# A change to a kernel

A Trainium2 kernel in raw Bass. Each change is traced through the code before it is run; then its result is given, and at the end why.

## The inputs

From the reference program:

~~~python
D_MODEL = 1024
BATCH = 1
SEQ = 256
DEPTH = 2
HEAD_DIM = 64
NA_HEADS = 8
DIFF_HEADS = 4
GQA_Q_HEADS = 8
GQA_KV_HEADS = 2
BRANCH_WIDTH = 512
N_BRANCHES = 3
D_FF = 2816
GRID_W = 64
NA_WIN_ROWS = 8
NA_WIN_COLS = 16
WINDOW = 128
BLOCK = 128
T5_BUCKETS = 32
T5_MAX_DIST = 128
T5_HEADS = DIFF_HEADS + GQA_Q_HEADS
NEG_INF = -1e30
EPS = 1e-6
PROJ_SPLITS = (
    NA_HEADS * HEAD_DIM, NA_HEADS * HEAD_DIM, NA_HEADS * HEAD_DIM,
    DIFF_HEADS * 2 * HEAD_DIM, DIFF_HEADS * 2 * HEAD_DIM, DIFF_HEADS * 2 * HEAD_DIM,
    GQA_Q_HEADS * HEAD_DIM, GQA_KV_HEADS * HEAD_DIM, GQA_KV_HEADS * HEAD_DIM,
)
W_IN_COLS = sum(PROJ_SPLITS)
PROJ_OFFSETS = tuple(sum(PROJ_SPLITS[:i + 1]) for i in range(len(PROJ_SPLITS) - 1))
CHUNK = 64
N_MEM = 256
N_A_LAYERS = DEPTH // 2
N_B_LAYERS = DEPTH - N_A_LAYERS
MAIN_WIDTH = 3 * D_MODEL // 4
MEM_WIDTH = D_MODEL // 4
MIX_WIDTH = MAIN_WIDTH + MEM_WIDTH
HG_HEAD_DIM = 128
HG_HEADS = MAIN_WIDTH // HG_HEAD_DIM
MEM_HEADS = 4
def setup_inputs(seed=0):
    out = dict(first_inputs(seed))
    for name, value in second_inputs(seed + 1).items():
        if name != "x":
            out[name + "_2"] = value
    return out
def setup_inputs(seed=0):
    import zlib
    import numpy as np
    out = dict(_drawn_inputs(seed))
    spreads = {}
    factors = {'b_gate': 8.0,
     'na_rpb': 3.627,
     'diff_subln_g': 3.693,
     'gqa_sink': 8.0,
     'ffn1_norm_2': 4.724,
     'mix_norm_2': 3.891,
     'mem_norm_2': 8.0,
     'mem_q_gain_2': 8.0,
     'mem_k_gain_2': 8.0,
     'hgrn_o_gain_2': 5.566,
     'fox_q_gain_2': 25.037,
     'kv_norm_2': 8.0,
     'fox_f_bias_2': 5.952,
     'fox_k_gain_2': 21.96,
     'ffn2_norm_2': 5.561}
    for name, (base, spread) in spreads.items():
        noise = np.random.default_rng([zlib.crc32(name.encode()), seed]).standard_normal(out[name].shape)
        drawn = base * np.exp(spread * noise) if base else spread * noise
        out[name] = __import__('jax').numpy.asarray(drawn.astype(out[name].dtype))
    for name, factor in factors.items():
        out[name] = (out[name] * factor).astype(out[name].dtype)
    return out
~~~

## The kernel

This version passes the check below. Parts that the changes do not touch are left out, as marked.

~~~python
import math
from contextlib import ExitStack
import numpy as np
import concourse.bass as bass
from concourse import mybir
F32 = mybir.dt.float32
F32R = mybir.dt.float32r
ALU = mybir.AluOpType
ACT = mybir.ActivationFunctionType
AX_X = mybir.AxisListType.X
P = 128
D_MODEL = 1024
SEQ = 256
DEPTH = 2
D_FF = 2816
KT = D_MODEL // P
# ... lines 17 to 23 left out
RING = 4
# ... lines 25 to 76 left out
        self.fill = [0] * 8
# ... lines 78 to 91 left out
def mixed_transformer(nc, A, C, out):
# ... lines 93 to 109 left out
             ("stats",), ("normed",), ("fox",), ("out", 3, R_FFN2 + KT),
             ("stats",), ("normed",), ("ffn", 7, None), ("store",)]
    SLOTS = {"start": 4, "ffn": FFN_SLOTS, "mix": 27, "branch": 6, "out": 4, "hgrn": 13, "kv": 7, "fox": 7}
    TOTAL = sum(SLOTS.get(p[0], 0) for p in PLAN)
    MIX_UNITS = ([("na", j, j * P) for j in range(4)] + [("diff", 4 + j, (4 + j) * P) for j in range(4)]
                 + [("gqa", 8 + j, 8 * P + (j // 2) * HD) for j in range(4)])
    BATCHES = [MIX_UNITS[2 * b:2 * b + 2] for b in range(6)]
    LOGIT_SLOTS = {6 + 3 * b: b for b in range(7)}
    TURN_SLOTS = {8 + 3 * b: b for b in range(6)}
    LOGIT_BANKS = ((5, 6), (7, 4))
    VALUE_BANK = 4
    V_SLOTS = {15: 8}
    TOKEN_SLOTS = {4: 0, 5: 2, 10: 4, 11: 6}
    MEM_UNITS = [("mem", j, j * P) for j in range(2)]
    def turn_banks(b):
        return [(4, 5), (6, 7)] if BATCHES[b][0][0] != "diff" else [(4,), (5,)]
    def unit_banks(k):
        return ((4, 5), (6, 7))[k], ((3, 6), (3, 4))[k], (5, 3)[k]
# ... lines 128 to 133 stand in the diff
        j, i = (z - 1) // 6, (z - 1) % 6
        if z == 0:
            return [("turn", 0, 0)]
        before = [("sums", j - 1, 0)] if j else []
        if j == HEADS:
            return before + [LAST_NORM] if i == 0 else []
        if i == 0:
            return ([("cross", j - 1, 0)] if j else []) + [("decay", j, 0)]
        if i == 1:
            return [("norm", (j - 3) // 2, 0)] if j in (3, 5) else []
        if i == 2:
            return [("decay", j, 1)]
        if j == HEADS - 1:
            return {3: before + [("scores", j, (0,))], 4: [("scores", j, (1,)), ("cross", j, 0)], 5: []}[i]
        return {3: [], 4: [("turn", j + 1, 0)], 5: before + [("scores", j, (0, 1))]}[i]
    def sums_bank(hh):
        return 6 if hh == HEADS - 1 else 3
    def norm_bank(p):
        return 7 if p == HEADS // 2 - 1 else 3
    def hgrn_order(s):
        z = 4 * s - 12 if s > 3 else -1
        at_ = {p: [("head", z + p - 1)] for p in range(4)} if s > 3 else {p: [] for p in range(4)}
        if s == 3:
            at_ = {0: [("mid", 0)], 1: [("head", 0)], 2: [("mid", 1), ("end", 0)], 3: [("head", 1)]}
        elif s == 4:
            at_ = {0: [], 1: [("end", 1), ("head", 3)], 2: [("head", 4)], 3: [("end", 2), ("head", 5)]}
        elif s == 5:
            at_ = {0: [("head", 6), ("end", 3)], 1: [("head", 7)], 2: [("head", 8)], 3: [("head", 9)]}
        elif s > 5:
            at_ = {p: [("head", 4 * s - 14 + p)] for p in range(4)}
# ... lines 164 to 167 left out
    with ExitStack() as ctx:
# ... lines 169 to 173 left out
        sb("weights", [P, RING * SLOT + 8])
        raw = nc.alloc_sbuf_tensor_at("raw", [P, RING, SLOT], F32, offset=ring_base)
        wlo = nc.alloc_sbuf_tensor_at("wlo", [P, RING, SLOT], F32R, offset=ring_base)
        whi = sb("whi", [P, RING, SLOT], F32R)
# ... lines 178 to 274 left out
        ps = ctx.enter_context(nc.psum_tensor("ps", [P, 8, 512], F32))
        ident, blk, pre, one = (cst[:, c:c + P] for c in (C_ID, C_BLK, C_PRE, C_ONE))
        gain = lambda tile, row: cols[:, tile, row:row + 1]
        raw_in = [sem(f"raw_in{i}") for i in range(RING)]
        hi_done, lo_done = sem("hi_done"), sem("lo_done")
        slot_done = sem("slot_done")
        acc_copied = sem("acc_copied")
        summed = sem("summed")
# ... lines 283 to 294 left out
        drained = [sem(f"drained{i}") for i in range(8)]
# ... lines 296 to 319 left out
        dve_link = sem("dve_link")
# ... lines 321 to 364 left out
        def _(sp):
            n = Place()
            def load(g, r, src):
                if not isinstance(g, int) or g >= RING:
                    sp.wait_ge(slot_done, g - (RING - 1))
# ... lines 370 to 373 left out
            for kind, *arg in PLAN:
                if kind not in SLOTS:
                    continue
                if kind == "ffn":
                    w_gate, w_up, w_down = ffn_w[arg[0]]
                    def pair(i, j):
                        for m, w in enumerate((w_gate, w_up)):
                            load(n.g + 2 * i + m, (n.g + 2 * j + m) % RING, k_tiles(w)[:, :, bass.ds(i * SEQ, SEQ)])
                    ring_loop(sp, FT // 2, pair)
                    for s in range(FT // 2):
                        g = n.g + FT + s
                        load(g, g % RING, slot_sources("down", w_down, s))
                else:
                    for s in range(SLOTS[kind]):
                        load(n.g + s, (n.g + s) % RING, slot_sources(kind, arg[0] if arg else 0, s))
# ... lines 389 to 405 left out
        def _(pool):
# ... lines 407 to 431 left out
            for kind, *arg in PLAN:
                if kind == "mix":
                    l = arg[0]
                    for u, (what, j, _) in enumerate(MIX_UNITS):
                        for c in range(1 if what == "diff" else 2):
# ... lines 437 to 452 left out
                            else:
                                head = j - 4 if what == "diff" else 4 + 2 * (j - 8) + c
                                src = bass.AP(t5_tab.tensor, head * 512, [[1, P], [1, 3 * P]])
# ... lines 456 to 459 left out
                elif (kind, *arg[:1]) == ("ffn", 3):
                    pool.wait_ge(slot_done, n.g)
                    pool.dma_start(hcst[:, :], C[:, C_SEG:C_CAUS]).then_inc(hcst_in, 16)
                elif (kind, *arg[:1]) == ("ffn", 5):
                    pool.wait_ge(slot_done, n.g)
# ... lines 465 to 472 left out
        def _(pe):
# ... lines 474 to 494 left out
            def weights(g):
                pe.wait_ge(lo_done, g + 1)
            def acc_bank(e):
                if not isinstance(e, int) or e >= 2:
                    pe.wait_ge(summed, e - 1)
# ... lines 500 to 503 left out
            def product(dsts, r, cols_, rhs, first, last):
                for dst, col in zip(dsts, cols_):
                    upper(dst, r, col, rhs, first)
                for dst, col in zip(dsts, cols_):
                    ins = lower(dst, r, col, rhs, last)
                return ins
            def part(ks, gr, er, rhs, nts=(0, 1), ends=(0, KT - 1)):
                for k in ks:
                    last = product([ps[:, 2 * (er % 2) + nt, :] for nt in nts], gr % RING, [k * SEQ + nt * P for nt in nts],
                                   rhs[:, k, :], k == ends[0], k == ends[1])
                return last
            def narrow(ks, g, i, rhs, bank=None, ends=(0, KT - 1)):
                one_bank = bank is not None or i >= 2
                for k in ks:
                    for nt in range(2):
                        w = slice(k * SEQ + nt * P, k * SEQ + (nt + 1) * P)
                        dst = ps[:, i % 2 if bank is None else bank, nt * SEQ:(nt + 1) * SEQ] if one_bank else ps[:, 2 * i + nt, 0:SEQ]
                        first = k == ends[0] and (nt == 0 or not one_bank)
                        mm(dst, whi[:, g % RING, w], rhs[:, k, 0:SEQ], start=first, stop=False, skip_group_check=True)
                        mm(dst, whi[:, g % RING, w], rhs[:, k, SEQ:], start=False, stop=False, skip_group_check=True)
                        last = mm(dst, wlo[:, g % RING, w], rhs[:, k, 0:SEQ], start=False, stop=k == ends[1], skip_group_check=True)
                return last
            def token_slot(g, e, bank, src, hooks=None, waits=None):
                weights(g)
                acc_bank(e)
                for k in range(KT):
                    if waits:
                        waits(k)
                    w_hi, w_lo = (w[:, g % RING, k * SEQ:(k + 1) * SEQ] for w in (whi, wlo))
# ... lines 533 to 540 left out
                last.then_inc(slot_done, 1)
            def narrow_slot(g, e, i, rhs, hooks):
                weights(g)
# ... lines 544 to 548 left out
                last.then_inc(slot_done, 1)
            def narrow_duo(g, rhs, waits, first):
                weights(g)
                for k in range(first):
                    waits(k)
                    narrow((k,), g, 0, rhs)
                weights(g + 1)
                narrow(range(4), g + 1, 1, rhs)
                statistics()
                for k in range(first, KT):
                    waits(k)
                    last = narrow((k,), g, 0, rhs)
                last.then_inc(slot_done, 1)
                narrow(range(4, KT), g + 1, 1, rhs).then_inc(slot_done, 1)
            def slot(g, gr, e, er, rhs, nts=(0, 1), hooks=None, waits=None):
                weights(g)
                acc_bank(e)
                for k in range(KT):
                    if waits:
                        waits(k)
# ... lines 569 to 571 left out
                last.then_inc(slot_done, 1)
                if waits and stats_due:
                    statistics()
            def duo(g, e, rhs, waits, first, second=4, order=tuple(range(KT))):
                ends = (order[0], order[-1])
                weights(g)
                acc_bank(e)
                for k in order[:first]:
                    waits(k)
                    part((k,), g, e, rhs, ends=ends)
                weights(g + 1)
                acc_bank(e + 1)
                part(order[:second], g + 1, e + 1, rhs, ends=ends)
                for k in order[first:]:
                    waits(k)
                    last = part((k,), g, e, rhs, ends=ends)
                last.then_inc(slot_done, 1)
                if stats_due:
                    statistics()
                part(order[second:], g + 1, e + 1, rhs, ends=ends).then_inc(slot_done, 1)
# ... lines 592 to 606 left out
            def unit_steps(units, L, PT, queries, keys, values, ready):
                turned, value_fill = {}, {}
                u0 = n.u
                def mid(k):
                    if k < len(units):
                        ready(k)
# ... lines 613 to 650 left out
            for kind, *arg in PLAN:
                if kind == "start":
# ... lines 653 to 666 left out
                    for k in range(KT):
                        h_in(k)
                        for nt in range(2):
                            upper(ps[:, nt, :], 0, k * SEQ + nt * P, hm[:, 0, k, :], k == 0)
                    weights(0)
                    for k in range(KT):
                        for nt in range(2):
                            last = lower(ps[:, nt, :], 0, k * SEQ + nt * P, hm[:, 0, k, :], k == KT - 1)
                    last.then_inc(slot_done, 1)
# ... lines 676 to 698 left out
                    slot(2, 2, 2, 2, hm[:, 1], hooks={4: token_factors}, waits=h_in)
# ... lines 700 to 707 left out
                elif kind == "ffn":
                    duo(n.g, n.e, h, h_in, 6)
# ... lines 710 to 728 left out
                    def down(nt):
                        return ps[:, 2 * ((n.e + nt // 2) % 2) + nt % 2 if nt < 4 else nt, :]
                    for s in range(FT // 2):
                        weights(n.g + s)
                        r = (n.g + s) % RING
                        if s == 0:
                            for m in range(2):
                                pe.wait_ge(summed, n.e - 1 + m)
                                for k in range(4):
# ... lines 738 to 740 left out
                                    last = product([down(nt) for nt in nts], r, [k * 512 + nt * P for nt in nts], act[:, k, :],
                                                   k == 0, False)
                        elif s == 5:
                            pe.wait_ge(act_lo, FT // 2 * (n.f + 1))
                            for nt in range(0, KT, 2):
                                for b in range(4, 8):
                                    if nt == 4 and n.fill[b]:
                                        pe.wait_ge(drained[b], n.fill[b])
                                for kk in range(2):
                                    last = product([down(nt), down(nt + 1)], r,
                                                   [kk * D_MODEL + nt * P, kk * D_MODEL + (nt + 1) * P], act[:, 20 + kk, :],
                                                   nt >= 4 and kk == 0, nt < 4 and kk == 1)
                                if nt < 4:
                                    last.then_inc(down_done, 1)
                        elif s == 10:
                            for nt in (0, 2):
                                for kk in range(4):
                                    last = product([down(4 + nt), down(5 + nt)], r, [kk * 512 + nt * P, kk * 512 + (nt + 1) * P],
                                                   act[:, 16 + kk, :], False, kk == 3)
                                if nt == 0:
                                    last.then_inc(down_done, 1)
                        else:
                            for kk in range(4):
# ... lines 764 to 767 left out
                                for nt in (0, 2):
                                    last = product([down(b0 + nt), down(b0 + nt + 1)], r,
                                                   [kk * 512 + nt * P, kk * 512 + (nt + 1) * P], act[:, k, :], False, False)
                                if arg[0] == 6 and (s, kk) == (1, 1):
                                    gate_totals()
                        last.then_inc(slot_done, 1)
# ... lines 774 to 776 left out
                elif kind == "mix":
# ... lines 778 to 817 left out
                    for s in range(27):
# ... lines 819 to 828 left out
                        if s == 0:
                            duo(n.g, n.e, h, h_in, 6)
# ... lines 831 to 837 left out
                elif kind == "branch":
                    for s in range(6):
                        weights(n.g + s)
# ... lines 841 to 853 left out
                        y0 = 4 * (0, 2, 1)[s // 2]
                        for nt in range(4):
                            dst = ps[:, 2 * ((n.e + s) % 2) + nt // 2, (nt % 2) * SEQ:(nt % 2 + 1) * SEQ]
                            for k in range(4):
                                w = slice(k * 512 + nt * P, k * 512 + (nt + 1) * P)
                                r = (n.g + s) % RING
                                mm(dst, whi[:, r, w], ymix[:, y0 + k, 0:SEQ], start=k == 0, stop=False)
                                mm(dst, whi[:, r, w], ymix[:, y0 + k, SEQ:], start=False, stop=False)
                                last = mm(dst, wlo[:, r, w], ymix[:, y0 + k, 0:SEQ], start=False, stop=k == 3)
                        last.then_inc(slot_done, 1)
                    n.g += 6
                    n.e += 6
                    n.h += 1
                elif kind == "out":
                    rhs, waits = (mrg, mrg, yh, yf)[arg[0]], h_in
                    if arg[0] == 2:
                        def waits(k):
                            if k >= 6:
# ... lines 872 to 877 stand in the diff
                        def tiles(s, ks):
                            for k in ks:
                                if k >= 6:
                                    pe.wait_ge(drained[2], av_fill[k - 6])
                                else:
                                    pe.wait_ge(y_lo, DEPTH + 3 + k + 1)
                                last = narrow((k,), n.g + s, s, rhs, FOX_OUT_BANKS[s], (OUT_ORDER[0], OUT_ORDER[-1]))
                            return last
                        weights(n.g)
                        acc_bank(n.e)
                        tiles(0, (6, 7, 0, 1))
                        values(6)
                        turned(7)
                        weights(n.g + 1)
                        acc_bank(n.e + 1)
                        tiles(1, (6, 7, 0, 1))
                        tiles(0, (2,))
                        values(7)
                        tiles(0, (3,))
                        tiles(1, (2, 3))
                        tiles(0, (4,))
                        tiles(1, (4,))
                        tiles(0, (5,)).then_inc(slot_done, 1)
                        tiles(1, (5,)).then_inc(slot_done, 1)
                        weights(n.g + 2)
                        pe.wait_ge(drained[3], n.fill[3])
                        tiles(2, OUT_ORDER).then_inc(slot_done, 1)
                        weights(n.g + 3)
# ... lines 906 to 918 stand in the diff
                    n.e += 4
                    n.x += 4
                elif kind == "hgrn":
                    e0 = n.e
                    turn_fill, cross_fill, sums_fill = {}, {}, {}
                    def head(what, hh, t):
                        if what == "turn":
                            pe.wait_ge(lf_done, hh // 2 + 1)
                            fill(2)
                            for t in range(TT):
                                last = nc.tensor.transpose(ps[:, 2, t * P:(t + 1) * P],
                                                           hlf[:, hh // 2 % 2, hh % 2, t * P:(t + 1) * P], ident)
                            last.then_inc(filled[2], 1)
                            turn_fill[hh] = n.fill[2]
                        elif what == "decay":
                            pe.wait_ge(drained[2], turn_fill[hh])
                            pe.wait_ge(seg_ready, 1)
                            def decays(dst, t_, rhs):
# ... lines 937 to 967 left out
                        elif what == "sums":
                            pe.wait_ge(summed, e0 + 3 * (hh // 2) + 3)
# ... lines 970 to 977 left out
                            for t in range(TT):
                                last = mm(outs[t], rows_[t], hS[:, t, :], start=False, stop=True, skip_group_check=True)
                            last.then_inc(filled[b], 1)
                        else:
                            root = hroot if hh == 1 else sq[:, 6:8, :]
                            b = norm_bank(hh)
                            b_, f_ = sums_fill[2 * hh + 1]
                            pe.wait_ge(drained[b_], f_)
                            fill(b)
                            mm(ps[:, b, :], one, root[:, :, :].rearrange("p a n -> p (a n)"), start=True, stop=True).then_inc(filled[b], 1)
                    q1 = n.q + 1
                    mid, end, mem_fill = unit_steps(MEM_UNITS, Lh, PTh, lambda k: hqm[:, k, :], lambda k: memk[:, 0, k, :],
                                          lambda k: memv[:, 0], lambda k: pe.wait_ge(qn_done, q1))
                    def turn_at(s, p):
                        for what, z in hgrn_order(s)[p]:
                            if what == "mid":
                                mid(z)
                            elif what == "end":
# ... lines 996 to 1002 stand in the diff
                        if s == 2:
                            qk_norm()
                        hooks = {2 * p + 1: (lambda p=p: turn_at(s, p)) for p in range(3)}
                        if s in (2, 5, 8):
                            token_slot(n.g + s, n.e + s, s % 2, h, hooks)
                        else:
                            narrow_slot(n.g + s, n.e + s, s, h, hooks)
                        turn_at(s, 3)
                    n.g += 13
                    n.e += 13
                    n.u += 2
                elif kind == "kv":
                    e0 = n.e
                    duo(n.g, n.e, hkv, h_in, 6)
                    for s in range(2, 7):
                        def between():
                            if s in (3, 5):
                                qk_norm(qn if s == 3 else sq[:, 6:8, :])
# ... lines 1021 to 1026 left out
                elif kind == "fox":
# ... lines 1028 to 1072 left out
                    for s in range(2, 7):
                        i = 2 * (s - 3)
                        def norm_of(s_):
                            if s_ == 2:
                                pe.wait_ge(summed, n.e + 2)
# ... lines 1078 to 1112 left out
        def _(act_e):
# ... lines 1114 to 1117 left out
            def load_roots():
                if table[0] != "roots":
                    nc.scalar.preload_act_table_set("natural_log_exp_and_others")
                table[0] = "roots"
            def split(g, gr):
                if isinstance(g, int) and g >= TOTAL:
                    return
                act_e.wait_ge(raw_in[gr % RING], 4 * g + (16 - 4 * (gr % RING)))
                if not isinstance(g, int) or g >= RING:
                    act_e.wait_ge(slot_done, g - (RING - 1))
                fn(whi[:, gr % RING, :], raw[:, gr % RING, :], ACT.Copy).then_inc(hi_done, 1)
# ... lines 1129 to 1153 left out
            def copy_out(g, c, e, er, only=None):
                if guard[c % 2]:
                    act_e.wait_ge(*guard[c % 2])
                act_e.wait_ge(slot_done, g + 1)
# ... lines 1158 to 1165 left out
            def token_out(g, bank, dst, scales):
                act_e.wait_ge(slot_done, g + 1)
# ... lines 1168 to 1170 left out
            def rsqrt(dst, srcs, width, drains, done):
                load_roots()
# ... lines 1173 to 1178 left out
            def qk_norm(src, ready):
                qk_squares(src, ready)
                qk_roots()
            def qk_squares(src, ready, dst=qn, free=0):
                act_e.wait_ge(*ready)
# ... lines 1184 to 1228 left out
            for kind, *arg in PLAN:
                if kind == "start":
# ... lines 1231 to 1256 left out
                    load_roots()
# ... lines 1258 to 1283 left out
                elif kind == "stats":
                    n.n += 1
                    load_roots()
                    stats_due.append(arg[0] if arg else "one")
                elif kind == "norm":
                    act_e.wait_ge(slot_done, n.g)
# ... lines 1290 to 1294 left out
                elif kind == "ffn":
# ... lines 1296 to 1322 left out
                    if n.f == 0:
                        load_roots()
# ... lines 1325 to 1336 left out
                    if arg[0] == 6:
                        act_e.wait_ge(fz_ready, 1)
                        load_roots()
# ... lines 1340 to 1469 left out
                elif kind == "out":
# ... lines 1471 to 1480 left out
                    for s in range(4):
                        if s == 2:
                            split(n.g + 5, n.g + 5)
                        if s == 3:
                            load_roots()
# ... lines 1486 to 1492 left out
                elif kind == "hgrn":
                    def head(what, hh, t):
                        if what == "turn":
                            n.use(2)
                            act_e.wait_ge(filled[2], n.fill[2])
                            fn(hlh[:, hh % 2].rearrange("p a n -> p (a n)"), ps[:, 2, 0:SEQ], ACT.Copy).then_inc(hl_hi, 1)
                        elif what == "decay":
                            if table[0] == "sigmoid":
                                load_roots()
                            for b in range(2):
                                n.use(4 + b)
                                act_e.wait_ge(filled[4 + b], n.fill[4 + b])
                                if t == b == 0:
                                    act_e.wait_ge(lf_done, hh // 2 + 1)
                                    fn(hX[:, hh % 2, 0, :], hlf[:, hh // 2 % 2, hh % 2, :], ACT.Exp)
                                l0 = 4 if t else 1
                                fn(hX[:, hh % 2, l0:4 * t + 4, b * P:(b + 1) * P],
                                   ps[:, 4 + b, 0:(4 * t + 4 - l0) * P].rearrange("p (a n) -> p a n", n=P),
                                   ACT.Exp).then_inc(drained[4 + b], 1)
                        elif what == "scores":
                            for t_ in t:
                                n.use(6 + t_)
                        elif what == "cross":
                            n.use(2)
                        elif what == "sums":
                            b = sums_bank(hh)
                            n.use(b)
                            act_e.wait_ge(filled[b], n.fill[b])
                            root = hroot if hh // 2 == 1 else sq[:, 6:8, :]
                            if hh == 4:
                                act_e.wait_ge(hn_mul, 1)
                            fn(sq[:, hh, :], ps[:, b, P:3 * P], ACT.Copy)
                            fn(root[:, hh % 2, :], ps[:, b, P:3 * P], ACT.Square).then_inc(drained[b], 1)
                        else:
                            root = hroot if hh == 1 else sq[:, 6:8, :]
                            flat = root[:, :, :].rearrange("p a n -> p (a n)")
                            b = norm_bank(hh)
                            n.use(b)
                            rsqrt(flat, [(flat, ps[:, b, :])], P, [b], hn_rs)
                    mid, end = unit_steps(MEM_UNITS, Lh, PTh, yh, lambda k: 6 + k)
                    def turn_at(s, p):
                        for what, z in hgrn_order(s)[p]:
# ... lines 1535 to 1538 left out
                            else:
                                for w in head_work(z):
                                    head(*w)
# ... lines 1542 to 1544 left out
                    for s in range(13):
                        if s < 2:
                            split(n.g + s + 2, n.g + s + 2)
                        if s == 0:
                            mean_log()
                            mean_root()
                        for p in range(3):
                            turn_at(s, p)
                        hp, part = ((s - 1) // 3, (s - 1) % 3) if s < 10 else (s - 10, 3)
                        t = accT[:, 1 if part == 2 else s % 2 if part == 3 else 0]
                        def logs():
                            act_e.wait_ge(f_gate, hp + 1)
                            fn(hlf[:, hp % 2], hlf[:, hp % 2], ACT.Ln).then_inc(lf_done, 1)
                        if s in (5, 6, 8, 9, 11):
                            turn_at(s, 3)
                        if s == 12:
                            split(n.g + 15, n.g + 15)
                        if s and part != 1:
                            act_e.wait_ge(summed, n.e + s + 1)
# ... lines 1564 to 1569 stand in the diff
                        if s == 12:
                            y_upper(1)
                        if s not in (5, 6, 8, 9, 11):
                            turn_at(s, 3)
                        if s == 11:
                            y_upper(0)
                        if s == 1:
                            load_roots()
                            b = 7
                            act_e.wait_ge(filled[b], n.use(b))
                            fn(qn[:, :, :].rearrange("p a n -> p (a n)"), ps[:, b, :], ACT.Ln, bias=epsc[:, 0:1],
                               scale=1.0 / HD).then_inc(drained[b], 1)
                            logs()
                            act_e.wait_ge(drained[b], n.fill[b])
                            fn(qn[:, :, :], qn[:, :, :], ACT.Exp, scale=-0.5).then_inc(qn_rs, 1)
                        if s == 0:
                            qk_squares(hqm[:, :, :], (summed, n.e + 1))
                        elif s < 12:
# ... lines 1588 to 1617 left out
                elif kind == "fox":
# ... lines 1619 to 1659 left out
                    for s in range(7):
                        if s == 0:
# ... lines 1662 to 1664 left out
                            qk_squares(fqm[:, :, :], (summed, n.e + 1), free=1)
                        elif s == 1:
                            qk_squares(fq[:, 0:2, :], (summed, n.e + 2), sq[:, 6:8, :], 1)
                            split(n.g + 3, n.g + 3)
                        elif s == 2:
                            load_roots()
# ... lines 1671 to 1678 left out
                            qk_squares(fq[:, 2:4, :], (summed, n.e + 3), free=1)
# ... lines 1680 to 1690 left out
                        if s == 3:
                            qk_squares(fq[:, 4:6, :], (summed, n.e + 4), sq[:, 6:8, :], 1)
                        if s >= 4:
                            act_e.wait_ge(summed, n.e + s + 1)
# ... lines 1695 to 1707 left out
        def _(dve):
# ... lines 1709 to 1714 left out
            def split(g, gr):
# ... lines 1716 to 1718 left out
                v.tensor_tensor(wlo[:, gr % RING, :], raw[:, gr % RING, :], whi[:, gr % RING, :].bitcast(F32), ALU.subtract)\
# ... lines 1720 to 1722 left out
            def add_up(dst, c, e, er, cr=None, scaled=True, root=None):
                dve.wait_ge(acc_copied, c + 1)
                v.tensor_tensor(dst, acc(er), accT[:, (c if cr is None else cr) % 2], ALU.add).then_inc(summed, 1)
                dve.wait_ge(summed, e + 1)
# ... lines 1727 to 1731 left out
            def token_taken(c, e):
                dve.wait_ge(acc_copied, c + 1)
                dve.wait_ge(summed, e)
                v.memset(tick[:, 0:1], 0.0).then_inc(summed, 1)
# ... lines 1736 to 1838 left out
            for kind, *arg in PLAN:
                if kind == "start":
# ... lines 1841 to 1862 left out
                    v.tensor_tensor(memk[:, 0], acc(0), accT[:, 0], ALU.add).then_inc(summed, 1)
# ... lines 1864 to 1880 left out
                    dve.wait_ge(summed, 1)
# ... lines 1882 to 1914 left out
                elif kind == "ffn":
# ... lines 1916 to 1957 left out
                    for s in range(FT // 2):
# ... lines 1959 to 1984 left out
                        if s in (5, 10):
                            dve.wait_ge(x_ready, n.x + 2 * (s // 5) - 2)
                            pair = (s // 5 * 2 - 2, s // 5 * 2 - 1)
                            for j in pair:
                                if j < 3:
                                    dve.wait_ge(down_done, 3 * (n.f - 1) + j + 1)
                                else:
                                    dve.wait_ge(slot_done, n.g + s + 1)
# ... lines 1993 to 2005 left out
                elif kind == "mix":
                    l = arg[0]
                    turned_last = {}
                    def reduce(b):
                        for i in range(2):
                            kind, j, _ = BATCHES[b][i]
                            for c in range(2):
# ... lines 2013 to 2032 left out
                                if kind == "gqa":
                                    head = 2 * (j - 8) + c
                                    sink = sinkc[:, l, head:head + 1]
# ... lines 2036 to 2064 left out
                    for s in range(27):
# ... lines 2066 to 2093 left out
                        elif s == 14:
# ... lines 2095 to 2101 left out
                            v.tensor_tensor(sq[:, 0, :], ps[:, b + 1, 0:SEQ], accT[:, c % 2, 1, :], ALU.add).then_inc(summed, 1)
                            dve.wait_ge(summed, e + 1)
# ... lines 2104 to 2116 left out
                elif kind == "branch":
                    Lw = Lmix[:, 0].rearrange("p c a n -> p (c a n)")
                    d4 = sq[:, 4:8, :].rearrange("p a n -> p (a n)")
                    for s in range(6):
# ... lines 2121 to 2136 left out
                        dve.wait_ge(slot_done, n.g + s + 1)
                        dve.wait_ge(z_post, n.post)
                        v.scalar_tensor_tensor(gt, gt, 1.0, ps[:, b:b + 2, :].rearrange("p b (a n) -> p (b a) n", a=2),
                                               ALU.add, ALU.mult).then_inc(summed, 1)
                        dve.wait_ge(acc_free, n.e + s)
                        v.memset(ssum[:, 0, 0, :], 0.0).then_inc(acc_free, 1)
                        if s >= 2:
                            dve.wait_ge(summed, n.e + s + 1)
# ... lines 2145 to 2150 left out
                                for m in (0, 2):
                                    dve.wait_ge(h_hi, 4 * n.h + 2 * (s - 4) + m // 2 + 1)
                                    hi = mrg[:, j + m:j + m + 2, 0:SEQ].bitcast(F32)
                                    v.scalar_tensor_tensor(mrg[:, j + m:j + m + 2, SEQ:], gt[:, m:m + 2], 0.5, hi,
                                                           ALU.mult, ALU.subtract).then_inc(h_lo, 1)
                    n.g += 6
                    n.e += 6
                    n.h += 1
                elif kind == "out":
                    if arg[0] == 3:
                        gates_of(2)
                        lower_part(5)
                        gated(6)
                        lower_part(6)
                        gated(7)
                        lower_part(7)
                        split(n.g + 2, n.g + 2)
                        split(n.g + 3, n.g + 3)
# ... lines 2169 to 2175 stand in the diff
                        v.tensor_tensor(x2, ps[:, b:b + 2, 0:SEQ], t, ALU.add).then_inc(x_ready, 1)
                        dve.wait_ge(x_ready, n.x + s + 1)
                        dve.wait_ge(summed, e)
                        v.memset(ssum[:, 0, 0, :], 0.0).then_inc(summed, 1)
                        dve.wait_ge(acc_free, e)
                        v.memset(ssum[:, 0, 1, :], 0.0).then_inc(acc_free, 1)
                    if arg[0] < 2:
                        split(n.g + 2, n.g + 2)
                    if arg[0] < 3:
                        residual(0)
                        residual(1)
                        split(n.g + 3, n.g + 3)
                    for s in range(4):
                        e = n.e + s
                        x2 = xT[:, 2 * s:2 * s + 2, :]
                        if arg[0] == 3:
                            dve.wait_ge(slot_done, n.g + s + 1)
                            src = ps[:, FOX_OUT_BANKS[s], :].rearrange("p (a n) -> p a n", a=2)
                            v.tensor_tensor(x2, x2, src, ALU.add).then_inc(x_ready, 1)
                            if s:
                                dve.wait_ge(summed, e)
                            v.memset(ssum[:, 0, 0, :], 0.0).then_inc(summed, 1)
# ... lines 2198 to 2205 left out
                    if arg[0] == 3:
                        dve.wait_ge(summed, n.e + 4)
# ... lines 2208 to 2211 left out
                elif kind == "hgrn":
                    def head(what, hh, t):
# ... lines 2214 to 2260 left out
                        elif what == "sums":
# ... lines 2262 to 2270 left out
                    def turn_at(s, p):
                        for what, z in hgrn_order(s)[p]:
# ... lines 2273 to 2276 left out
                            else:
                                for w in head_work(z):
                                    head(*w)
                    def y_gates(p):
                        dve.wait_ge(z_post, n.post0 + 7 + p)
                        gate = hg[:, 2 * p:2 * p + 2, :]
                        link(v.scalar_tensor_tensor(gate, gate, 1.0, accT[:, p % 2], ALU.add, ALU.mult))
                    def y_gated(p):
                        pair = sq[:, 2 * p:2 * p + 2, :]
                        dve.wait_ge(hn_mul, p + 1)
                        v.tensor_tensor(pair, pair, hg[:, 2 * p:2 * p + 2, :], ALU.mult).then_inc(hg_mul, 1)
                    def y_lower(p):
                        n.y_hi += 1
                        dve.wait_ge(y_hi, n.y_hi)
                        yb = yh[:, 2 * p:2 * p + 2, :]
                        v.tensor_tensor(yb[:, :, SEQ:], sq[:, 2 * p:2 * p + 2, :], yb[:, :, 0:SEQ].bitcast(F32), ALU.subtract)\
                            .then_inc(y_lo, 1)
                    n.post0, n.half = n.post, 0
                    def split_at(s, p):
                        if p == (3 if s < 6 or s == 12 else 0 if s % 3 == 0 else 2) and s > 1:
                            split(n.g + s + 2, n.g + s + 2)
                    for s in range(13):
                        if s == 0:
                            v.memset(hS[HD:, :, 0:HD], 0.0)
                            split(n.g + 2, n.g + 2)
                        for p in range(3):
                            if s > 2:
                                split_at(s, p)
                            turn_at(s, p)
# ... lines 2306 to 2315 stand in the diff
                        src = ps[:, 2 * s:2 * s + 2, 0:SEQ] if s < 2 else ps[:, s % 2, :].rearrange("p (a n) -> p a n", a=2)
                        dve.wait_ge(slot_done, n.g + s + 1)
                        dve.wait_ge(rstd_ready, n.n)
                        if s and part != 1 and n.post > n.post0:
                            dve.wait_ge(z_post, n.post)
                        if s and part == 1:
                            for a in range(TT):
                                last = v.tensor_scalar(hnat[:, hp % 2, a, :], ps[:, s % 2, a * SEQ:(a + 1) * SEQ],
                                                       rstd[:, SEQ + a:SEQ + a + 1], None, ALU.mult)
                            last.then_inc(summed, 1)
                        elif part >= 2 and s:
                            v.scalar_tensor_tensor(dst, src, 0.5, rstd2, ALU.mult, ALU.mult).then_inc(summed, 1)
                        else:
# ... lines 2329 to 2334 stand in the diff
                            dve.wait_ge(z_post, n.post)
                            q_ = hq[:, 2 * hp:2 * hp + 2, :]
                            link(v.scalar_tensor_tensor(q_, q_, 1.0, t, ALU.add, ALU.mult))
                        turn_at(s, 3)
                        if s == 1:
                            split(n.g + 3, n.g + 3)
                        if s and part == 0:
                            dve.wait_ge(z_post, n.post)
                            for i in range(2):
                                hh = 2 * hp + i
                                link(v.tensor_scalar(t[:, i, :], t[:, i, :], lbc[:, 3, hh:hh + 1], lbc[:, 2, hh:hh + 1],
                                                     ALU.mult, ALU.add))
                            v.tensor_scalar(hk[:, 2 * hp:2 * hp + 2, :], t, -1.0, 1.0, ALU.mult, ALU.add)
                            v.tensor_scalar(hlf[:, hp % 2], t, 1e-18, None, ALU.max).then_inc(f_gate, 1)
                        if s == 1:
                            qk_norm(hqm[:, :, :], gain(1, R_MQ))
                        if s in (8, 11):
# ... lines 2352 to 2359 stand in the diff
                    y_gated(2)
                    v.memset(ssum[:, 0, 0, :], 0.0).then_inc(acc_free, 13)
                    y_lower(2)
                    n.g += 13
                    n.e += 13
                    n.u += 2
                elif kind == "kv":
                    for s in range(7):
                        split(n.g + s + AHEAD, n.g + s + AHEAD)
                        if s == 4:
                            qk_norm(fk[:, 0:2, :], gain(1, R_FK))
                        c, e = n.c + s, n.e + s
                        if s < 3:
                            add_up(fk[:, 2 * s:2 * s + 2, :], c, e, e)
                        elif s < 6:
                            token_taken(c, e)
                        else:
                            dve.wait_ge(acc_copied, c + 1)
                            v.tensor_tensor(fz[:, 0, :], ps[:, 2 * (e % 2) + 1, 0:SEQ], accT[:, c % 2, 1, :], ALU.add).then_inc(summed, 1)
                            dve.wait_ge(summed, e + 1)
# ... lines 2380 to 2389 left out
                elif kind == "fox":
# ... lines 2391 to 2464 left out
                    for s in range(7):
# ... lines 2466 to 2479 left out
                        dve.wait_ge(slot_done, n.g + s + 1)
                        dve.wait_ge(rstd_ready, n.n)
                        v.tensor_tensor(dst, src, rstd2, ALU.mult).then_inc(summed, 1)
# ... lines 2483 to 2514 left out
~~~

## The check

Each version is built for the chip and then run in the instruction-level simulator with its race detector on. The run must end, and the outputs must be finite and agree with the reference within bounds. A version can fail by a data race, a semaphore race, a deadlock, NaN or inf, wrong values, a read of memory that it has not written, or a refusal by the build. The simulator fills memory that was never written with NaN and refuses most reads of bytes that still belong to an earlier tile.

## Change 1, to the kernel above

~~~diff
--- before.py
+++ after.py
@@ -128,6 +128,7 @@
     FOX_UNITS = [("mem", j) for j in range(2)] + [("fox", j) for j in range(6)]
     OUT_ORDER = (6, 7, 0, 1, 2, 3, 4, 5)
     FOX_OUT_BANKS = (1, 0, 3, 1)
+    HGRN_OUT_BANKS = (4, 2, 0, 2)
     HEADS = 6
     LAST_NORM = ("norm", HEADS // 2 - 1, 0)
     def head_work(z):
@@ -872,6 +873,8 @@
                                 pe.wait_ge(drained[unit_banks(k - 6)[2]], mem_fill[k - 6])
                             else:
                                 if k == 0:
+                                    head("sums", HEADS - 1, 0)
+                                elif k == 2:
                                     head(*LAST_NORM)
                                 pe.wait_ge(y_lo, DEPTH + k // 2 + 1)
                     if arg[0] == 3:
@@ -906,13 +909,32 @@
                         pe.wait_ge(x_ready, n.x + 1)
                         tiles(3, OUT_ORDER).then_inc(slot_done, 1)
                     elif arg[0] == 2:
-                        pe.wait_ge(summed, n.e)
+                        def tiles(s, ks, ready=None):
+                            for k in ks:
+                                if ready:
+                                    ready(k)
+                                last = product([ps[:, HGRN_OUT_BANKS[s] + nt, :] for nt in range(2)], (n.g + s) % RING,
+                                               [k * SEQ + nt * P for nt in range(2)], rhs[:, k, :], k == OUT_ORDER[0], k == OUT_ORDER[-1])
+                            return last
+                        weights(n.g)
+                        for b in (4, 5):
+                            pe.wait_ge(drained[b], n.fill[b])
+                        tiles(0, OUT_ORDER[:6], waits)
+                        weights(n.g + 1)
                         for b in (2, 3):
                             pe.wait_ge(drained[b], n.fill[b])
-                        duo(n.g, n.e, rhs, waits, 6, 6, OUT_ORDER)
+                        tiles(1, OUT_ORDER[:6])
+                        tiles(0, OUT_ORDER[6:], waits).then_inc(slot_done, 1)
+                        tiles(1, OUT_ORDER[6:]).then_inc(slot_done, 1)
+                        weights(n.g + 2)
+                        pe.wait_ge(summed, n.e)
+                        tiles(2, OUT_ORDER).then_inc(slot_done, 1)
+                        weights(n.g + 3)
+                        pe.wait_ge(summed, n.e + 2)
+                        tiles(3, OUT_ORDER).then_inc(slot_done, 1)
                     else:
                         duo(n.g, n.e, rhs, waits, 4)
-                    if arg[0] < 3:
+                    if arg[0] < 2:
                         for s in range(2, 4):
                             slot(n.g + s, n.g + s, n.e + s, n.e + s, rhs)
                     n.g += 4
@@ -996,7 +1018,7 @@
                                 end(z)
                             else:
                                 for w in head_work(z):
-                                    if w != LAST_NORM:
+                                    if w not in (LAST_NORM, ("sums", HEADS - 1, 0)):
                                         head(*w)
                     narrow_duo(n.g, h, h_in, 6)
                     for s in range(2, 13):
@@ -1564,6 +1586,8 @@
                             dst = t if part == 0 else (hg if part == 3 else hq)[:, 2 * hp:2 * hp + 2, :]
                             fn(dst, t, ACT.Sigmoid if part == 0 else ACT.Tanh).then_inc(z_post, 1)
                             table[0] = "sigmoid" if part == 0 else "tanh"
+                            if s == 12:
+                                load_roots()
                         elif s > 2:
                             load_roots()
                             logs()
@@ -2169,7 +2193,7 @@
                     def residual(s):
                         e = n.e + s
                         x2 = xT[:, 2 * s:2 * s + 2, :]
-                        b = 2 * (e % 2)
+                        b = HGRN_OUT_BANKS[s] if arg[0] == 2 else 2 * (e % 2)
                         t = accT[:, e % 2]
                         dve.wait_ge(slot_done, n.g + s + 1)
                         link(v.tensor_tensor(t, ps[:, b:b + 2, SEQ:], x2, ALU.add))
@@ -2306,10 +2330,6 @@
                             if (s, p) == (11, 0):
                                 y_gates(0)
                                 y_gated(0)
-                            if (s, p) == (12, 1):
-                                y_lower(0)
-                                y_gates(1)
-                                y_gated(1)
                         hp, part = ((s - 1) // 3, (s - 1) % 3) if s < 10 else (s - 10, 3)
                         t = accT[:, 1 if part == 2 else s % 2 if part == 3 else 0]
                         dst = hqm[:, :, :] if s == 0 else t
@@ -2329,6 +2349,10 @@
                             v.tensor_tensor(dst, src, rstd2, ALU.mult).then_inc(summed, 1)
                         if s and part != 1:
                             n.post += 1
+                        if s == 12:
+                            y_lower(0)
+                            y_gates(1)
+                            y_gated(1)
                         if s == 2 or s >= 6:
                             split_at(s, 3)
                         if part == 2 and s:
@@ -2352,8 +2376,8 @@
                             normed((s - 8) // 3)
                         if s == 12:
                             y_lower(1)
+                            y_gates(2)
                             split(n.g + 15, n.g + 15)
-                            y_gates(2)
                         if 2 < s < 6:
                             split_at(s, 3)
                     normed(2)
~~~

### Trace

**Step 1. Inventory, in diff order.**
- `HGRN_OUT_BANKS = (4, 2, 0, 2)`: output slots use bank pairs 4/5, 2/3, 0/1, 2/3.
- `waits(k)` for out 2: `k == 0` now issues `head("sums", 5, 0)`, and `k == 2` issues `LAST_NORM`.
- PE out 2: local `tiles` replaces `duo` and the two `slot` calls. Waits on `drained[2..5]`, `summed`, `lo_done`; four `slot_done` increments.
- PE hgrn `turn_at`: skips sums of head 5 as well as the last norm.
- ACT: `load_roots()` after the tanh of slot 12.
- DVE `residual`: bank from the new table when `arg[0] == 2`.
- DVE hgrn: `y_lower(0)`, `y_gates(1)`, `y_gated(1)` move from (12, 1) to after the `summed` write of slot 12; `y_gates(2)` moves ahead of `split(n.g + 15)`.

**Step 2. Where does head 5 land in the order?** In slot 12 the heads are `4 * s - 14 + p` = 34, 35, 36, 37. z=34 gives j=5, i=3: sums 4 and scores (0,). z=35 gives scores (1,) and cross 5. z=36 gives nothing. z=37 gives j=6, i=0: sums 5 and the last norm. The PE skips both items of z=37, and `OUT_ORDER` = 6,7,0,1,2,3,4,5 makes `waits` issue sums at the third tile and norm at the fifth. Each is issued once, since only `tiles(0, ...)` receives `waits`. ACT and DVE keep sums before norm in `turn_at(12, 3)`, so fill counts match in order.

**Step 3. Does the delayed sums keep its captured state?** It waits `summed, e0 + 3 * (hh // 2) + 3`, which is e0+9. `e0` is set at hgrn and next at kv; out itself does not set it. `sums_bank(5)` is 6 and `norm_bank(2)` is 7, so neither touches output pair 4/5. The norm waits on `sums_fill[5]`, recorded two tiles earlier at `k == 0`. Lines 970 to 977 are left out. The dictionary entry still exists before `k == 2` uses it.

**Step 4. Can the PE and the others block one another?** PE slot 0 needs `lo_done` for the 13th following slot. DVE does `split_at(11, 2)` since 11 % 3 is 2, giving n.g+13. `drained[4]` and `drained[5]` cover the last decay, z=33 at slot 11, drained by ACT there. `waits(6)` and `waits(7)` need the mem units in banks 5 and 3, ended at slots 3 and 4. Sums is then issued before the first `y_lo` wait.

`y_lo` DEPTH+1 needs `y_lower(0)`. DVE now runs it after slot 12's summation; its `y_hi` comes from ACT's `y_upper(0)` at slot 11. `y_gated(1)` needs `hn_mul` 2, from norm 1 at z=32, slot 11 p=2. ACT's `y_upper(1)` comes before its `turn_at(12, 3)`; its gate product is issued by DVE before DVE's own `turn_at(12, 3)`. So ACT does not wait there on DVE work that waits for ACT's sums.

At `k == 2` the norm needs ACT's drain of bank 6, then `y_lo` DEPTH+2 from `y_lower(1)`, after `y_upper(1)`. At `k == 4` the third pair follows the norm already issued. The `weights(n.g + 1)` wait needs split n.g+14 in `split_at(12, 3)`, before DVE's tail. No cycle appears in the printed lines.

**Step 5. Are the moved gate operands intact?** `y_gates(1)` reads `accT[:, 1]`. Slot 11 used `accT[:, 1]`; slot 12 uses `s % 2` = 0. Writing slot 12 first therefore leaves buffer 1 alone. `y_gates(0)` read buffer 0 at (11, 0), before slot 12 writes it. The increments of `z_post` fall at slots 1,3,4,6,7,9,10,11,12, nine in all. `y_gates(1)` waits for +8, slot 11; `y_gates(2)` waits for +9, slot 12. Both are issued by ACT without need of the later DVE split. `residual(0)` may reuse `accT`, but it follows on DVE after the linked `y_gates(2)`.

**Step 6. Activation tables.** The tanh is issued, then `load_roots()` changes the set, after `table[0] = "tanh"`. Later work there is Copy, Square, Ln and Exp, which already ran with that set. The last norm's call finds "roots". This closes on the assignment order.

**Step 7. PSUM hazards inside out.** Slot 0 writes 4/5 after both drains. Slot 1 writes 2/3 after `drained[2]` and `drained[3]` at full fills; cross 5 in bank 2 and sums 4 in bank 3 are included. The old accumulation in pair 2/3 was slot 1 of hgrn, whose `summed` is far below e0+9. Slot 2 writes 0/1 after `summed, n.e`, so slots 11 and 12 (banks 1 and 0) are read. Slot 3 reuses 2/3 after `summed, n.e + 2`, which `residual(1)` increments after waiting for `x_ready`.

The first matmul per region is k=6 with start, the last is k=5. Each `nt` owns its own bank, so an interleaved group in another bank does not clear its bits; the Trainium skill's PSUM page puts the clearing at bank by quadrant. Outputs are 512 fp32, one bank each. The split of each group is never reopened.

**Step 8. Does DVE read the right pair?** `b = HGRN_OUT_BANKS[s]` serves `residual(0)` and `residual(1)`, with `slot_done` n.g+1 and n.g+2. PE increments these in order: slot 0, then slot 1. The calls for s=2 and 3 are in left-out lines 2198 to 2205; calling `residual(s)` would pick the new bank.

**Step 9. What follows out?** The next ffn begins with `duo(n.g, n.e, h, h_in, 6)` and `acc_bank(e)`, requiring `summed` at n.e+3 relative to out's base. That proves residual(2) is finished, not residual(3). The ffn's first pair is `2 * (e % 2)`. If e is odd, it is pair 2/3, which slot 3 now holds. Two mix blocks would cancel each other's parity, and 13 hgrn slots would make e odd if the other phases are even; the increments of `n.e` in start, ffn and mix are not printed.

Protection would then have to come from `h_in(0)` or `weights`. If DVE's low part of h comes after its four residuals, DVE order and residual's `x_ready` wait close it. If it is interleaved per pair, a matmul could overlap residual(3)'s reads, a race. The lines making h are left out.

**Step 10. Pair 4/5 afterwards.** The ffn's `down` reaches banks 4 to 7 only from `s == 5`, behind h and `slot_done` chains. Residual(0) had to finish before x tiles 0 and 1 existed, so those reads are ordered.

**Step 11. Weighing.** The printed waits cover every new access within out, and no deadlock or stale operand was found. The riskiest access is slot 3 in banks 2/3: its write is closed by `pe.wait_ge(summed, n.e + 2)`, but its reader against the next ffn rests on unseen h ordering. The forecast is a pass, with a PSUM data race at that handover as the main alternative.

Verdict before the run: it passes the check (chance of passing: 60 in 100).

### Result

The version failed with a data race.

~~~text
PsumBankConflict: PSUM bank conflict (core 0): DVE READ(ps) and the earlier PE WRITE(ps) both use PSUM bank 2, partitions 0-31, and nothing orders them: the earlier instruction is PE instruction #9628 and engine DVE is only synchronized with PE instructions through #9605.
Prior Instruction I-9064 :  PE Matmult out=[dt.float32@ps_set+1024:[[4096, 128], [1, 256]]] in=[dt.float32r@h_set+2560:[[4096, 128], [1, 256]], dt.float32r@wlo_50_set+1280:[[8192, 128], [1, 128]]] start_tensor_calc=False stop_tensor_calc=False tile_size=(128, 128) tile_position=(0, 0) 
Current Instruction I-17495 : DVE TensorTensor wait:S[slot_done]>=260 out=[dt.float32@accT_set:[[1024, 128], [1, 512]]] in=[dt.float32@ps_set+1280:[[4096, 128], [512, 2], [1, 256]], dt.float32@xT_set+1536:[[2048, 128], [1, 512]]] op=AluOpType.add  update:S[dve_link]++1
~~~

## Trying a fix

Step 9 found it: I-17495 is residual(3), x tile 6 at xT_set+1536, reading bank 2 after slot_done 260. PE #9628 is the ffn duo's k=5, after summed n.e+3 only. Slot 3 needs a pair the first ffn part leaves alone; 4/5 is free after residual(0).

~~~diff
--- before.py
+++ after.py
@@ -129,5 +129,5 @@
     OUT_ORDER = (6, 7, 0, 1, 2, 3, 4, 5)
     FOX_OUT_BANKS = (1, 0, 3, 1)
-    HGRN_OUT_BANKS = (4, 2, 0, 2)
+    HGRN_OUT_BANKS = (4, 2, 0, 4)
     HEADS = 6
     LAST_NORM = ("norm", HEADS // 2 - 1, 0)
~~~

PE tiles and DVE residual share the table, so both move. Slot 3's existing wait for summed n.e + 2 covers residual(0)'s reads of 4/5. The ffn's second acc_bank waits for residual(3) before any later use of those banks. The statistics bank is in left-out lines, but duo calls statistics after that wait. A second fault hidden behind the first remains the main risk, and a modest one. Chance of passing: 87 in 100.

The patched version passed the check.

The run confirms that the race is gone and that no other fault fails the check; the patched version was not run on a chip. The patch cures the fault and keeps the change's overlap. Slot 3's kept wait for `n.e + 2` is one `residual` more than pair 4/5 needs. "after summed n.e+3 only" holds for `summed` alone: `weights` and `h_in` are also waited for.

## Why change 1 failed

The deciding rule comes from the code's wait arithmetic. `acc_bank(e)` waits for `summed` at `e - 1`, and `residual(s)` raises it to out's `n.e + s + 1`, so the first part of the ffn's `duo` is one `residual` short of the last. Before the change, the parity formula put slot 3 in pair 0/1, whose next writer waits for `residual(3)` through `acc_bank(e + 1)`.

A chip can be harmed: the Trainium skill's PSUM page makes TensorE writing and VectorE reading one bank and quadrant at once a collision, and the ffn's first matmul can overwrite sums not yet read (not run).

The trace in hindsight. Step 9 reached the right place, then left it open: "If e is odd, it is pair 2/3, which slot 3 now holds." It already had the wait one `residual` short. The parity could be carried further: two mix layers cancel whatever their size, branch and out add 6 and 4, and hgrn adds 13. With start and ffn even, which is likely though their increments of `n.e` are not printed, `e` is odd. The message settles it: the matmul that reads tile 5 of `h` writes bank 2.

The hope that h would appear only after all four residuals went against `duo(n.g, n.e, h, h_in, 6)`, which waits tile by tile and defers tiles 6 and 7, those of `residual(3)`. Step 11 then found the waits within out sufficient and forecast a pass, although the protection against the overwrite lies across the boundary to the ffn. Step 4 is also off where it says that the mem units "ended at slots 3 and 4": `hgrn_order` places `("end", 2)` in slot 4 and `("end", 3)` in slot 5. That is still before out, so the slip is harmless.

To carry over. When a change moves an accumulator slot to another bank pair, check the next phase's first writer of that pair: its waits together must cover the last reader in the new layout, with the rotation parity worked out.
